# A change to a kernel

A Trainium2 kernel in raw Bass. Each change is traced through the code before it is run; then its result is given, and at the end why.

## The inputs

From the reference program:

~~~python
D_MODEL = 1024
BATCH = 1
SEQ = 256
DEPTH = 2
HG_HEADS = 4
HG_W = D_MODEL // 4
HG_DK = HG_W // HG_HEADS
ML_HEADS = 4
ML_W = D_MODEL // 4
ML_DH = ML_W // ML_HEADS
FX_HEADS = 8
FX_W = D_MODEL // 2
FX_DH = FX_W // FX_HEADS
D_MIX = HG_W + ML_W + FX_W
SPLIT_SIZES = (HG_W, HG_W, HG_W, HG_W, ML_W, ML_W, ML_W, ML_HEADS, ML_HEADS, ML_W, FX_W, FX_W, FX_W, FX_HEADS)
D_IN = 4 * HG_W + 4 * ML_W + 2 * ML_HEADS + 3 * FX_W + FX_HEADS
CONV_K = 4
CHUNK = 64
Q_BLOCK = 128
D_FF = ((8 * D_MODEL // 3 + 127) // 128) * 128
N_EXPERTS = 8
TOP_K = 2
D_FF_EXPERT = 7 * D_MODEL // 2
EXPERT_BLOCK = 256
N_DENSE = (DEPTH + 1) // 2
N_MOE = DEPTH // 2
EPS = 1e-6
kernel_name = "hymba_style_hgrn2_mlstm_fox_moe"
_drawn_inputs = setup_inputs
def setup_inputs(seed: int = 0) -> dict:
    key = jax.random.key(seed)
    ks = jax.random.split(key, 24)
    f32 = jnp.float32
    def nrm(k, shape, scale):
        return jax.random.normal(k, shape, f32) * scale
    return {
        "x": nrm(ks[0], (BATCH, SEQ, D_MODEL), 1.0),
        "attn_norm": 1.0 + nrm(ks[1], (DEPTH, D_MODEL), 0.02),
        "w_in": nrm(ks[2], (DEPTH, D_MODEL, D_IN), D_MODEL ** -0.5),
        "hgrn_lb": nrm(ks[3], (DEPTH, HG_W), 0.5),
        "hgrn_norm": 1.0 + nrm(ks[4], (DEPTH, HG_W), 0.02),
        "mlstm_conv": nrm(ks[5], (DEPTH, CONV_K, 2 * ML_W), CONV_K ** -0.5),
        "mlstm_b_i": nrm(ks[6], (DEPTH, ML_HEADS), 0.1),
        "mlstm_b_f": jnp.linspace(3.0, 6.0, ML_HEADS, dtype=f32)[None, :] + nrm(ks[7], (DEPTH, ML_HEADS), 0.1),
        "mlstm_norm": 1.0 + nrm(ks[8], (DEPTH, ML_W), 0.02),
        "fox_b_f": jnp.linspace(1.0, 6.0, FX_HEADS, dtype=f32)[None, :] + nrm(ks[9], (DEPTH, FX_HEADS), 0.1),
        "w_out": nrm(ks[10], (DEPTH, D_MIX, D_MODEL), D_MIX ** -0.5),
        "ffn_norm": 1.0 + nrm(ks[11], (DEPTH, D_MODEL), 0.02),
        "dense_w_gate": nrm(ks[12], (N_DENSE, D_MODEL, D_FF), D_MODEL ** -0.5),
        "dense_w_up": nrm(ks[13], (N_DENSE, D_MODEL, D_FF), D_MODEL ** -0.5),
        "dense_w_down": nrm(ks[14], (N_DENSE, D_FF, D_MODEL), D_FF ** -0.5),
        "router": nrm(ks[15], (N_MOE, D_MODEL, N_EXPERTS), D_MODEL ** -0.5),
        "moe_w_gate": nrm(ks[16], (N_MOE, N_EXPERTS, D_MODEL, D_FF_EXPERT), D_MODEL ** -0.5),
        "moe_w_up": nrm(ks[17], (N_MOE, N_EXPERTS, D_MODEL, D_FF_EXPERT), D_MODEL ** -0.5),
        "moe_w_down": nrm(ks[18], (N_MOE, N_EXPERTS, D_FF_EXPERT, D_MODEL), D_FF_EXPERT ** -0.5),
        "final_norm": 1.0 + nrm(ks[19], (D_MODEL,), 0.02),
    }
def setup_inputs(seed=0):
    import zlib
    import numpy as np
    out = dict(_drawn_inputs(seed))
    spreads = {}
    factors = {'hgrn_norm': 7.991,
     'mlstm_b_i': 64.0,
     'mlstm_norm': 4.786,
     'final_norm': 22.561,
     'ffn_norm': 2.864}
    for name, (base, spread) in spreads.items():
        noise = np.random.default_rng([zlib.crc32(name.encode()), seed]).standard_normal(out[name].shape)
        drawn = base * np.exp(spread * noise) if base else spread * noise
        out[name] = __import__('jax').numpy.asarray(drawn.astype(out[name].dtype))
    for name, factor in factors.items():
        out[name] = (out[name] * factor).astype(out[name].dtype)
    return out
~~~

## The kernel

This version passes the check below. Parts that the changes do not touch are left out, as marked.

~~~python
from contextlib import ExitStack
import concourse.bass as bass
# ... lines 3 to 8 stand in the diff
AX = mybir.AxisListType
EPS = 1e-6
BIG = 1e30
BANK = 512
def kernel_body(nc, x, attn_norm, w_in, hgrn_lb, hgrn_norm, mlstm_conv, mlstm_b_i,
# ... lines 14 to 16 left out
    _, SEQ, D = x.shape
    DEPTH = w_in.shape[0]
    T = SEQ // P
    KD = D // P
    HW = hgrn_norm.shape[1]
    FW = D - 2 * HW
    DH = 64
    NH = HW // DH
# ... lines 25 to 27 left out
    NE = router.shape[2]
# ... lines 29 to 38 left out
    SLABS = [[(HF0, HW), (HQ0, HW)], [(MQ0, 2 * HW)], [(FQ0, FW)], [(FK0, FW)], [(FV0, FW)],
             [(MV0, HW), (MO0, HW)], [(HI0, 2 * HW)]]
    FEATURE_MAJOR = [True, True, True, True, False, False, False]
    NHALF = 2 * len(SLABS)
    STEPS = NHALF - 2
# ... lines 44 to 60 stand in the diff
            return ctx.enter_context(nc.sbuf_tensor(name, shape, dt))
        def sem(name):
            return ctx.enter_context(nc.semaphore(name))
        ps = [ctx.enter_context(nc.psum_tensor(f"bank{i}", [P, BANK], F32)) for i in range(8)]
# ... lines 65 to 72 stand in the diff
        PT = last_slot[:, 3072:4096]
        OM = last_slot[:, 0:1024].rearrange("p (t h d) -> p t h d", t=T, h=2 * NH)
        SQ = last_slot[:, 1024:2048].rearrange("p (t h d) -> p t h d", t=T, h=2 * NH)
# ... lines 76 to 98 stand in the diff
        MM = sb("MM", [P, 2 * P])
        LM = sb("LM", [P, 8, P])
        SEL = sb("SEL", [NH, NH, P])
        mhalf = sb("mhalf", [P, 2 * NH])
        PR = sb("PR", [68, P])
        PC = sb("PC", [P, 68])
# ... lines 105 to 108 left out
        LB = sb("LB", [P, 5, 2])
# ... lines 110 to 120 left out
        PCa = PC[:, 0:16].rearrange("p (l c) -> p l c", l=DEPTH)
        PCf = PC[:, 16:32].rearrange("p (l c) -> p l c", l=DEPTH)
        PCc = PC[:, 32:64].rearrange("p (l j c) -> p l j c", l=DEPTH, j=CK)
# ... lines 124 to 149 stand in the diff
        s_prT = sem("param_rows_turned")
        s_pc = sem("param_cols_ready")
        s_lb = sem("lower_bound_steps")
# ... lines 153 to 157 left out
        s_xt = sem("normalised_turned")
        s_hT = sem("hT_ready")
        s_res = sem("residual_added")
# ... lines 161 to 189 left out
        s_S = sem("attn_scores")
# ... lines 191 to 222 left out
        s_lg = sem("router_logits")
        s_rt = sem("routing_steps")
        s_rx = sem("routing_exp")
        s_rk = sem("routing_ranks")
# ... lines 227 to 243 stand in the diff
        s_gi = sem("mlstm_g_turned")
        s_fr = sem("residual_final")
# ... lines 246 to 251 stand in the diff
        RT_DIFF = RT_CHOSEN + 1
        block = ctx.enter_context(nc.Block())
        @block.sync
        def _(sp):
            sp.dma_start(X[:, :, :], x[0].rearrange("(t p) d -> p t d", p=P)).then_inc(s_x, 16)
            sp.dma_start(PR[0:16, :], attn_norm.rearrange("l (c p) -> (l c) p", p=P)).then_inc(s_par, 16)
            sp.dma_start(PR[16:32, :], ffn_norm.rearrange("l (c p) -> (l c) p", p=P)).then_inc(s_par, 16)
            sp.dma_start(PR[32:64, :], mlstm_conv.rearrange("l j (c p) -> (l j c) p", p=P)).then_inc(s_par, 16)
            sp.dma_start(PR[64:68, :], hgrn_lb.rearrange("l (c p) -> (l c) p", p=P)).then_inc(s_par, 16)
            for l in range(DEPTH):
                for src, c0, n in ((mlstm_b_i, 0, NH), (mlstm_b_f, NH, NH), (fox_b_f, 2 * NH, NFH)):
                    sp.dma_start(GB[:, l, c0:c0 + n], src[l:l + 1, :].to_broadcast([P, n])).then_inc(s_par, 16)
                wi = w_in[l].rearrange("(k p) n -> p k n", p=P)
                sp.dma_start(WG[:, l, :, 0:2 * NH], wi[:, :, MI0:MI0 + 2 * NH]).then_inc(s_par, 16)
                sp.dma_start(WG[:, l, :, 2 * NH:16], wi[:, :, FF0:FF0 + NFH]).then_inc(s_par, 16)
            def slot(s, k, n):
                return ring[:, s * SLOT:s * SLOT + k * n].rearrange("p (k n) -> p k n", k=k)
            released = {}
            def claim(u):
                if u - RING in released:
                    sp.wait_ge(*released[u - RING])
                return u % RING
            def columns(u, w, pieces):
                s, at = claim(u), 0
# ... lines 276 to 281 left out
            def rows(u, w, r0, n):
                s = claim(u)
                sp.dma_start(slot(s, n // P, D), w[r0:r0 + n, :].rearrange("(j p) n -> p j n", p=P))\
                    .then_inc(w_loaded[s], LOADED)
            for l in range(DEPTH):
                u = unit_base[l]
                for i, pieces in enumerate(SLABS):
                    columns(u + i, w_in[l], pieces)
                    released[u + i] = (s_pp, NHALF * l + 2 * i + 2)
                    if l == 0 and i == 0:
                        for ll in range(DEPTH):
                            sp.dma_start(HNG[:, ll, 0:HW], hgrn_norm[ll:ll + 1, :].to_broadcast([P, HW])).then_inc(s_par, 16)
                            sp.dma_start(HNG[:, ll, HW:], mlstm_norm[ll:ll + 1, :].to_broadcast([P, HW])).then_inc(s_par, 16)
                        sp.dma_start(RW[:, :, :], router[0].rearrange("(k p) e -> p k e", p=P)).then_inc(s_par, 16)
# ... lines 296 to 300 left out
                if l == 0:
                    for c0, n in DCH:
                        columns(u, dense_w_gate[0], [(c0, n)])
                        columns(u + 1, dense_w_up[0], [(c0, n)])
                        rows(u + 2, dense_w_down[0], c0, n)
                        blocks = (c0 + n) // P
# ... lines 307 to 337 stand in the diff
            sp.wait_ge(s_lg, 1)
            sp.dma_start(fgain, final_norm.rearrange("(a d) -> a d", a=1).to_broadcast([P, D])).then_inc(s_fg, 16)
            for t in range(T):
                sp.wait_ge(s_fin, t + 1)
                sp.dma_start(out[0, t * P:(t + 1) * P, :], XN[:, t, :]).then_inc(s_out, 16)
            sp.wait_ge(s_out, 16 * T)
        @block.gpsimd
        def _(pool):
# ... lines 346 to 350 left out
            def select(ap, op, pattern, base, mult, fill):
                pool.wait_ge(s_cst, n[0])
                done(pool.affine_select(out=ap, in_=ap, compare_op=op, fill=fill, base=base,
                                        pattern=pattern, channel_multiplier=mult))
# ... lines 355 to 390 left out
            for l in range(DEPTH):
# ... lines 392 to 395 left out
                for k in range(1, LEVELS):
# ... lines 397 to 402 left out
                    pool.tensor_tensor(KDk[:, k % 2, :], HK[:, :], DX[:, k % 2, :], ALU.mult).then_inc(s_kd, 1)
                pool.wait_ge(s_gr, l + 1)
                pool.tensor_scalar(G2[:, :, NH:, :], G2[:, :, NH:, :], 0.5, 0.5, ALU.mult, ALU.add).then_inc(s_g2, 1)
                pool.wait_ge(s_g2, 2 * l + 1)
                g2 = G2[:, :, :, :].rearrange("p t h d -> p t (h d)")
                pool.tensor_tensor(g2, g2, HNG[:, l, :].unsqueeze(1).to_broadcast([P, T, 2 * HW]), ALU.mult).then_inc(s_g2, 1)
                for t in range(T):
                    pool.wait_ge(s_hs, T * l + t + 1)
                    pool.tensor_scalar(hs[:, 1, t, :], hs[:, 0, t, :], 1.0 / DH, EPS, ALU.mult, ALU.add).then_inc(s_hr0, 1)
# ... lines 412 to 417 stand in the diff
        def _(act):
            def square_sums(i):
                if i == 0:
                    act.wait_ge(s_x, 16)
# ... lines 422 to 429 stand in the diff
                b = ps[i % 2]
                two = b[:, :].rearrange("p (c t) -> p c t", c=2)
                t = i % 2
                if i == 0:
                    act.copy(FZ, b[:, :]).then_inc(s_pe, 1)
                elif i == 1:
                    act.copy(HQ[:, :], b[:, :]).then_inc(s_pe, 1)
                elif i in (2, 3):
                    act.wait_ge(s_pad, l + 1)
                    act.copy(MR[:, 2 * t:2 * t + 2, CK - 1:], two).then_inc(s_pe, 1)
                elif i in (4, 5):
                    act.mul(FQ[:, 2 * t:2 * t + 2, :], two, SCALE).then_inc(s_pe, 1)
                elif i in (6, 7):
                    act.copy(FK[:, 2 * t:2 * t + 2, :], two).then_inc(s_pe, 1)
                elif i in (8, 9):
                    act.copy(FV[:, t, :], b[:, :]).then_inc(s_pe, 1)
                elif i in (10, 11):
                    act.copy(VM[:, t, :, 0:DH], b[:, 0:HW].rearrange("p (h d) -> p h d", h=NH))
                    act.copy(G2[:, t, NH:, :], b[:, HW:].rearrange("p (h d) -> p h d", h=NH)).then_inc(s_pe, 1)
# ... lines 449 to 489 left out
            for l in range(DEPTH):
# ... lines 491 to 501 left out
                else:
                    for c in range(2):
                        ins = act.activation(HK[:, 256 * c:256 * c + 256], NK[:, 256 * c:256 * c + 256], ACT.Exp,
                                             scale=-1.0, bias=LB[:, 3, c:c + 1])
# ... lines 506 to 531 left out
                act.activation(G2[:, :, NH:, :], G2[:, :, NH:, :], ACT.Tanh, scale=0.5).then_inc(s_gr, 1)
                act.wait_ge(s_ho, l + 1)
                act.copy(OM[:, :, 0:NH, :], ps[0][:, :].rearrange("p (t h d) -> p t h d", t=T, h=NH)).then_inc(s_oc, 1)
# ... lines 535 to 543 left out
                act.copy(mixT[:, 0:4, 0:P], ps[3][:, :].rearrange("p (c t) -> p c t", c=4)).then_inc(s_me, 1)
                square_sums(2 * l + 1)
                if l == 0:
                    for i in range(DFF // P):
                        act.wait_ge(s_gu, i + 1)
# ... lines 549 to 575 stand in the diff
        def _(dve):
            def bc(ap, shape):
                return ap.to_broadcast(shape)
            def normalise(i):
                dve.wait_ge(s_rms, i + 1)
                for t in range(T):
                    dve.tensor_scalar(XN[:, t, :], X[:, t, :], st[:, i, 1, t:t + 1], None, ALU.mult).then_inc(s_xn, 1)
            def turned(i, gain):
                for b in range(4):
                    t, c = b // 2, 4 * (b % 2)
                    dve.wait_ge(s_xt, 4 * i + b + 1)
                    dve.tensor_tensor(hT[:, c:c + 4, t * P:(t + 1) * P], ps[b][:, :].rearrange("p (c t) -> p c t", c=4),
                                      bc(gain[:, c:c + 4].unsqueeze(2), [P, 4, P]), ALU.mult).then_inc(s_hT, 1)
            def add_residual(ready):
                for n in range(2):
                    for t in range(T):
                        ready(n, t)
                        xs = X[:, t, n * BANK:(n + 1) * BANK]
                        dve.tensor_tensor(xs, xs, ps[4 + 2 * n + t][:, :], ALU.add).then_inc(s_res, 1)
# ... lines 595 to 667 left out
            for l in range(DEPTH):
# ... lines 669 to 747 left out
                for t in range(T):
# ... lines 749 to 754 left out
                    dve.tensor_tensor(OM[:, t, NH:, :], ps[1 + t][:, 0:NH * 65].rearrange("p (h e) -> p h e", h=NH)[:, :, 0:DH],
                                      bc(dn[:, 1, t, :].unsqueeze(2), [P, NH, DH]), ALU.mult).then_inc(s_oh, 1)
                for t in range(T):
                    dve.wait_ge(s_sq, T * l + t + 1)
                    dve.tensor_reduce(hs[:, 0, t, :], SQ[:, t, :, :], AX.X, ALU.add).then_inc(s_hs, 1)
                for t in range(T):
                    dve.wait_ge(s_hr, T * l + t + 1)
                    dve.wait_ge(s_oh, T * (l + 1))
                    dve.tensor_tensor(OM[:, t, :, :], OM[:, t, :, :], bc(hs[:, 1, t, :].unsqueeze(2), [P, 2 * NH, DH]),
                                      ALU.mult).then_inc(s_on, 1)
                    dve.wait_ge(s_on, T * l + t + 1)
                    dve.wait_ge(s_g2, 2 * l + 2)
                    dve.tensor_tensor(OM[:, t, :, :], OM[:, t, :, :], G2[:, t, :, :], ALU.mult).then_inc(s_og, 1)
                dve.wait_ge(s_mt, T * l + 2)
                dve.tensor_copy(mixT[:, 0:4, P:SEQ], ps[0][:, :].rearrange("p (c t) -> p c t", c=4)).then_inc(s_me1, 1)
                add_residual(lambda n, t: dve.wait_ge(s_wo, 4 * l + 2 * n + t + 1))
                normalise(2 * l + 1)
                turned(2 * l + 1, PCf[:, l, :])
                if l == 0:
                    for i in range(DFF // P):
                        dve.wait_ge(s_sg, i + 1)
                        if i >= 4:
# ... lines 777 to 782 stand in the diff
                step[0] += 1
                dve.wait_ge(s_rt, step[0])
            def row(r):
                return RT[:, r, :].rearrange("p (t e) -> p t e", t=T)
            def top(src, eq, cs, first, v):
# ... lines 788 to 827 left out
            def by_job(dst, src):
                then(dve.tensor_tensor(oh[1], oh[0], bc(src.unsqueeze(1), full), ALU.mult))
                then(dve.tensor_reduce(dst, oh[1], AX.X, ALU.add))
            by_job(JB[:, 2, :], cidx[:, 1, :])
            then(dve.tensor_copy(jobs[:, 0:16], JB[:, 2, :]))
            dve.tensor_copy(jobs[:, 16:17], JB[:, 1, 15:16]).then_inc(s_jl, 1)
# ... lines 834 to 865 stand in the diff
            for t in range(T):
                dve.wait_ge(s_xn, 2 * (2 * DEPTH) + t + 1)
                dve.tensor_tensor(XN[:, t, :], XN[:, t, :], fgain, ALU.mult).then_inc(s_fin, 1)
        @block.tensor
        def _(pe):
            def turn(i):
                for b in range(4):
                    t, c0 = b // 2, 4 * (b % 2)
# ... lines 874 to 876 left out
                    ins.then_inc(s_xt, 1)
            def wslot(s, k, n):
                return ring[:, s * SLOT:s * SLOT + k * n].rearrange("p (k n) -> p k n", k=k)
            def unit(u, k, n):
                pe.wait_ge(w_loaded[u % RING], LOADED * (u // RING + 1))
                return wslot(u % RING, k, n)
            def project(l, i):
# ... lines 884 to 888 left out
                if FEATURE_MAJOR[s]:
                    for f in range(2):
                        c0 = (2 * (i % 2) + f) * P
# ... lines 892 to 922 left out
            def attn_scores(l, g):
                if g == 0:
                    pe.wait_ge(s_e0, 8 * (l + 1))
                    pe.wait_ge(s_pe, NHALF * l + 8)
                    pe.wait_ge(s_ls, 2 * l + 2)
                else:
                    pe.wait_ge(s_ex, 3 * l + g)
                heads = range(NFH) if g == 0 else range(4 * (g - 1), 4 * g)
                w, qt = (P, 0) if g == 0 else (SEQ, 1)
                for h in heads:
                    p, c = h % 2, h // 2
                    r = slice(DH * p, DH * p + DH)
                    o = ps[4 + p][:, (c * w) % BANK:(c * w) % BANK + w]
                    nlf = GA[:, 2, :, 2 * NH + h:2 * NH + h + 1]
                    pe.matmul(o, FQ[r, c, qt * P:(qt + 1) * P], FK[r, c, 0:w], start=True, stop=False)
                    if g:
                        pe.matmul(o[:, P:], nlf[:, 1, :].to_broadcast([P, P]), UO[:, 0:P], start=False, stop=False,
                                  skip_group_check=True)
                    pe.matmul(o[:, w - P:], ident[:, :], NM[:, :], start=False, stop=False, skip_group_check=True)
                    ins = pe.matmul(o, nlf[:, 0, :].to_broadcast([P, P]), UO[:, 0:w], start=False, stop=True)
                ins.then_inc(s_S, 1)
# ... lines 944 to 971 left out
            for l in range(DEPTH):
# ... lines 973 to 984 left out
                pe.matmul(ps[7][:, 36:40], UO[:, 0:P], GA[:, 1, 1, NH:2 * NH], start=False, stop=True).then_inc(s_cb, 1)
                for k in range(STEPS):
# ... lines 987 to 992 left out
                    if k == 2:
# ... lines 994 to 997 left out
                        for h in range(NH):
                            ins = pe.matmul(ps[4 + h // 2][:, (h % 2) * SEQ:(h % 2 + 1) * SEQ], SEL[:, h, :], gT[:, :],
                                            start=True, stop=True)
                        ins.then_inc(s_gb, 1)
                    if k < LEVELS:
# ... lines 1003 to 1013 stand in the diff
                        pe.wait_ge(s_lc, LEVELS * (l + 1))
                        for h in range(NH):
                            c, p = h // 2, h % 2
                            r = slice(DH * p, DH * p + DH)
                            ins = pe.matmul(ps[2 + p][:, c * SEQ:(c + 1) * SEQ], MC[r, 2 + c, 0:P], MC[r, c, :],
# ... lines 1019 to 1067 left out
                if l == 0:
                    NB = DFF // P
                    ub = len(SLABS) + 2
                    def down(i):
# ... lines 1072 to 1092 left out
                    down(NB - 2)
                    down(NB - 1)
            for t in range(T):
                for k in range(KD):
# ... lines 1097 to 1102 stand in the diff
            pe.matmul(ps[7][:, 40:48], UO[:, P:], m[0], start=True, stop=False)
# ... lines 1104 to 1166 stand in the diff
def kernel(**inputs):
    import numpy as _np
    import concourse.bacc as _bacc
# ... lines 1170 to 1177 left out
    shape = _np.shape(inputs['x'])
# ... lines 1179 to 1182 left out
~~~

## The check

Each version is built for the chip and then run in the instruction-level simulator with its race detector on. The run must end, and the outputs must be finite and agree with the reference within bounds. A version can fail by a data race, a semaphore race, a deadlock, NaN or inf, wrong values, a read of memory that it has not written, or a refusal by the build. The simulator fills memory that was never written with NaN and refuses most reads of bytes that still belong to an earlier tile.

## Change 1, to the kernel above

~~~diff
--- before.py
+++ after.py
@@ -3,6 +3,7 @@
 from concourse import mybir
 P = 128
 F32 = mybir.dt.float32
+F32R = mybir.dt.float32r
 I32 = mybir.dt.int32
 ALU = mybir.AluOpType
 ACT = mybir.ActivationFunctionType
@@ -44,17 +45,27 @@
     LEVELS = 9
     SLOT = KD * BANK
     RING = 6
-    ERING = RING + 1
     DCH = [(c, min(BANK, DFF - c)) for c in range(0, DFF, BANK)]
     ECH = [(c, BANK) for c in range(0, FE, BANK)]
     LAYER_UNITS = [len(SLABS) + 2 + 3 * len(DCH), len(SLABS) + 2]
     unit_base = [0, LAYER_UNITS[0]]
     UNITS = sum(LAYER_UNITS)
-    JOB_UNITS = 3 * len(ECH)
-    assert UNITS % RING == 0 and JOB_UNITS % ERING == 0
+    NCH = len(ECH)
+    ORDER = []
+    for c in range(NCH):
+        ORDER += [("gate", c, 0), ("gate", c, 1), ("up", c, 0), ("up", c, 1)]
+        if c:
+            ORDER += [("down", c - 1, 0), ("down", c - 1, 1)]
+    ORDER += [("down", NCH - 1, 0), ("down", NCH - 1, 1)]
+    AT = {piece: q for q, piece in enumerate(ORDER)}
+    NPC = len(ORDER)
+    PIECE = SLOT // 2
+    RAW = 7
+    SPLIT = 3
+    assert UNITS % RING == 0 and NPC % RAW == 0 and NPC % SPLIT == 0
     LOADED = 32
-    PER_JOB = JOB_UNITS // ERING
-    uses_before = [UNITS // RING] * RING + [0]
+    SHARED = 42240
+    MAXJOBS = NE + 2 * SEQ // (P + 1)
     NCAND = 2 * NE
     with ExitStack() as ctx:
         def sb(name, shape, dt=F32):
@@ -65,8 +76,19 @@
         X = sb("X", [P, T, D])
         XN = sb("XN", [P, T, D])
         hT = sb("hT", [P, KD, SEQ])
-        ring = sb("ring", [P, ERING * SLOT])
-        last_slot = ring[:, RING * SLOT:ERING * SLOT]
+        shared = -(-nc.sbuf_base // 32) * 32
+        sb("arena", [P, SHARED])
+        taken = {"layers": 0, "experts": 0}
+        def phase(which, name, shape, dt=F32):
+            at = taken[which]
+            n = 1
+            for d in shape[1:]:
+                n *= d
+            taken[which] = at + (n + 7) // 8 * 8
+            assert taken[which] <= SHARED, (which, name)
+            return nc.alloc_sbuf_tensor_at(name, shape, dt, offset=shared + 4 * at)
+        ring = phase("layers", "ring", [P, RING * SLOT])
+        last_slot = phase("layers", "attention", [P, 4096])
         FQ = last_slot[:, 0:1024].rearrange("p (c t) -> p c t", c=4)
         FK = last_slot[:, 1024:2048].rearrange("p (c t) -> p c t", c=4)
         FV = last_slot[:, 2048:3072].rearrange("p (t n) -> p t n", t=T)
@@ -76,23 +98,23 @@
         XNf = XN[:, :, :].rearrange("p t d -> p (t d)")
         FZ, TMP, LS, NK = (XNf[:, i * 512:(i + 1) * 512] for i in range(4))
         PP = [XNf[:, g * 1024:(g + 1) * 1024] for g in range(2)]
-        HQ = sb("HQ", [P, 512])
-        HK = sb("HK", [P, 512])
-        LF = sb("LF", [P, 512])
-        B = sb("B", [P, 512])
-        DX = sb("DX", [P, 2, 512])
-        QD = sb("QD", [P, 2, 512])
-        KDk = sb("KDk", [P, 2, 512])
-        SC = sb("SC", [P, 2, 4, P])
-        SX = sb("SX", [P, 2, 2, P])
-        HV = sb("HV", [P, T, HW])
-        MC = sb("MC", [P, 4, SEQ])
-        ER = sb("ER", [P, NH * 384])
+        HQ = phase("layers", "HQ", [P, 512])
+        HK = phase("layers", "HK", [P, 512])
+        LF = phase("layers", "LF", [P, 512])
+        B = phase("layers", "B", [P, 512])
+        DX = phase("layers", "DX", [P, 2, 512])
+        QD = phase("layers", "QD", [P, 2, 512])
+        KDk = phase("layers", "KDk", [P, 2, 512])
+        SC = phase("layers", "SC", [P, 2, 4, P])
+        SX = phase("layers", "SX", [P, 2, 2, P])
+        HV = phase("layers", "HV", [P, T, HW])
+        MC = phase("layers", "MC", [P, 4, SEQ])
+        ER = phase("layers", "ER", [P, NH * 384])
         MR = ER[:, 0:4 * (SEQ + 3)].rearrange("p (c t) -> p c t", c=4)
         E = ER[:, :].rearrange("p (c q n) -> p c q n", c=2, q=2)
-        VM = sb("VM", [P, T, NH, DH + 1])
-        G2 = sb("G2", [P, T, 2 * NH, DH])
-        mixT = sb("mixT", [P, KD, SEQ])
+        VM = phase("layers", "VM", [P, T, NH, DH + 1])
+        G2 = phase("layers", "G2", [P, T, 2 * NH, DH])
+        mixT = phase("layers", "mixT", [P, KD, SEQ])
         ident = sb("ident", [P, P])
         UO = sb("UO", [P, 2 * P])
         NM = sb("NM", [P, P])
@@ -124,26 +146,38 @@
         PCl = PC[:, 64:68].rearrange("p (l c) -> p l c", l=DEPTH)
         SG = [XNf[:, i * 256:(i + 1) * 256] for i in range(4)]
         HT = [XNf[:, 1024 + i * 256:1280 + i * 256] for i in range(4)]
-        xeT = MC[:, :, :].rearrange("p a b -> p (a b)").rearrange("p (c s) -> p c s", c=KD)
-        hid = [HV[:, :, :].rearrange("p a b -> p (a b)"), HQ[:, :]]
-        hidT = [HK[:, :], LF[:, :]]
-        ye = mixT[:, 0:4, :].rearrange("p a b -> p (a b)")
-        sil = [DX[:, 0, :], DX[:, 1, :]]
-        selS = mixT[:, 4, :].rearrange("p (t s) -> p t s", t=T)
-        selG = mixT[:, 5, :].rearrange("p (t s) -> p t s", t=T)
-        selGT = mixT[:, 6, :]
+        raw = phase("experts", "raw", [P, RAW, PIECE])
+        high = phase("experts", "high", [P, SPLIT, PIECE], F32R)
+        low = phase("experts", "low", [P, SPLIT, PIECE], F32R)
+        XGh = phase("experts", "XGh", [P, T, D], F32R)
+        XGl = phase("experts", "XGl", [P, T, D], F32R)
+        egain = phase("experts", "egain", [P, D])
+        xeh = phase("experts", "xeh", [P, KD, P], F32R)
+        xel = phase("experts", "xel", [P, KD, P], F32R)
+        sil = phase("experts", "sil", [P, 2, BANK])
+        hid = phase("experts", "hid", [P, 2, BANK])
+        hdh = phase("experts", "hdh", [P, 2, BANK], F32R)
+        hdl = phase("experts", "hdl", [P, 2, BANK], F32R)
+        yeh = phase("experts", "yeh", [P, D], F32R)
+        yel = phase("experts", "yel", [P, D], F32R)
+        selS = phase("experts", "selS", [P, T, P])
+        selR = phase("experts", "selR", [P, T, P], F32R)
+        selT = phase("experts", "selT", [P, SEQ], F32R)
+        gcol = phase("experts", "gcol", [P, T])
+        gslot = phase("experts", "gslot", [P, 1])
         fgain = hT[:, 0:4, :].rearrange("p a b -> p (a b)")
         iota = sb("iota", [P, P])
         cidx = sb("cidx", [P, 2, 16])
-        RT = sb("RT", [P, 12, 16])
+        RT = phase("experts", "RT", [P, 12, 16])
         RV = sb("RV", [P, 8, T])
-        RC = sb("RC", [P, 4, T, 16])
-        OH = QD[:, 0, :].rearrange("p (i n) -> p i n", i=2)
+        RC = phase("experts", "RC", [P, 4, T, 16])
+        OH = phase("experts", "OH", [P, 2, 256])
         JB = sb("JB", [P, 5, 16])
         jobs = sb("jobs", [P, 32], I32)
         s_x = sem("x_loaded")
         s_par = sem("params_loaded")
-        w_loaded = [sem(f"slot{i}_loaded") for i in range(ERING)]
+        w_loaded = [sem(f"slot{i}_loaded") for i in range(RING)]
+        raw_loaded = [sem(f"raw{i}_loaded") for i in range(RAW)]
         s_fg = sem("final_gain_loaded")
         s_out = sem("out_stored")
         s_cst = sem("consts_ready")
@@ -227,17 +261,25 @@
         s_jl = sem("job_list")
         s_sel = sem("job_selection")
         s_gx = sem("job_gathered")
-        s_xe = sem("job_tokens")
-        s_sgT = sem("job_selection_turned")
-        s_sgc = sem("job_selection_copied")
-        s_eg = sem("expert_gate")
-        s_eu = sem("expert_up")
+        s_sT = sem("job_selection_turned")
+        s_sTc = sem("job_selection_copied")
+        s_eg0 = sem("expert_gain_loaded")
+        s_xg = sem("tokens_with_gain")
+        s_xgh = sem("tokens_high")
+        s_xgl = sem("tokens_low")
+        s_hi = sem("piece_high")
+        s_lo = sem("piece_low")
+        s_used = sem("piece_used")
+        s_xh = sem("job_tokens_high")
+        s_xl = sem("job_tokens_low")
         s_es = sem("expert_silu")
         s_eh = sem("expert_hidden")
         s_et = sem("expert_hidden_turned")
-        s_ec = sem("expert_hidden_copied")
-        s_ed = sem("expert_down")
-        s_ey = sem("expert_out_copied")
+        s_hh = sem("expert_hidden_high")
+        s_hl = sem("expert_hidden_low")
+        s_yz = sem("expert_out_cleared")
+        s_yh = sem("expert_out_high")
+        s_yl = sem("expert_out_low")
         s_cz = sem("expert_combined")
         s_ca = sem("expert_added")
         s_me1 = sem("mix_turned_copied_tile1")
@@ -246,6 +288,10 @@
         s_fin = sem("final_scaled")
         def halves(ap, k):
             return ap.rearrange("p (n m) -> p n m", m=2 ** k)
+        def nth_piece(j, q):
+            return NPC * j + q + 1
+        def nth_use(j, q):
+            return NPC * j + q + 1 + SPLIT
         consts = []
         NPAR = 16 * (4 + 5 * DEPTH + 2 * DEPTH + 1)
         RT_CHOSEN = 13
@@ -307,31 +353,30 @@
                         released[u] = released[u + 1] = (s_gu, blocks)
                         released[u + 2] = (s_dd, blocks)
                         u += 3
-            def job_released(i, j):
-                sp.wait_ge((s_eg, s_eu, s_ed)[i % 3], j * len(ECH) + i // 3 + 1)
             def job(j, e):
-                for i in range(JOB_UNITS):
-                    s = i % ERING
-                    c0, n = ECH[i // 3]
-                    if i >= ERING:
-                        job_released(i - ERING, j)
-                    elif not isinstance(j, int):
-                        job_released(i + JOB_UNITS - ERING, j - 1)
-                    elif s < RING:
-                        claim(UNITS + s)
+                for q, (kind, c, h) in enumerate(ORDER):
+                    c0, n = ECH[c]
+                    if q >= RAW or not isinstance(j, int):
+                        sp.wait_ge(s_lo, nth_piece(j, q - RAW))
                     else:
+                        claim(UNITS + q // 2)
+                    if kind == "down":
+                        m = n // 2
+                        src = moe_w_down[0, bass.ds(e, 1), c0 + h * m:c0 + (h + 1) * m, :]
+                        k = m // P
+                    else:
+                        m = D // 2
+                        w = moe_w_gate if kind == "gate" else moe_w_up
+                        src = w[0, bass.ds(e, 1), h * m:(h + 1) * m, c0:c0 + n]
+                        k = m // P
+                    sp.dma_start(raw[:, q % RAW, :].rearrange("p (k n) -> p k n", k=k),
+                                 src.rearrange("o (k p) n -> p (o k) n", p=P)).then_inc(raw_loaded[q % RAW], 16)
+                    if isinstance(j, int) and q == RAW - 1:
                         sp.wait_ge(s_res, 12)
-                    if i % 3 < 2:
-                        w = (moe_w_gate, moe_w_up)[i % 3]
-                        src = w[0, bass.ds(e, 1), :, c0:c0 + n].rearrange("o (k p) n -> p (o k) n", p=P)
-                        dst = slot(s, KD, n)
-                    else:
-                        src = moe_w_down[0, bass.ds(e, 1), c0:c0 + n, :].rearrange("o (j p) n -> p (o j) n", p=P)
-                        dst = slot(s, n // P, D)
-                    sp.dma_start(dst, src).then_inc(w_loaded[s], LOADED)
+                        sp.dma_start(egain[:, :], ffn_norm[DEPTH - 1:DEPTH, :].to_broadcast([P, D])).then_inc(s_eg0, 16)
             job(0, 0)
             sp.wait_ge(s_jl, 1)
-            njobs = sp.value_load(jobs[0:1, 16:17], min_val=2, max_val=NCAND)
+            njobs = sp.value_load(jobs[0:1, 16:17], min_val=2, max_val=MAXJOBS)
             with sp.Fori(1, njobs) as j:
                 e = sp.value_load(jobs[0:1, bass.ds(j, 1)], min_val=0, max_val=NE - 1)
                 job(j, e)
@@ -412,6 +457,10 @@
                     pool.wait_ge(s_hr0, T * l + t + 1)
                     pool.tensor_tensor(hs[:, 1, t, :], hs[:, 1, t, :], mhalf[:, :], ALU.pow).then_inc(s_hr, 1)
                 inv_rms(2 * l + 1)
+            pool.wait_ge(s_eg0, 16)
+            for t in range(T):
+                pool.wait_ge(s_xt, 4 * (2 * DEPTH - 1) + 2 * t + 2)
+                pool.tensor_tensor(XN[:, t, :], XN[:, t, :], egain[:, :], ALU.mult).then_inc(s_xg, 1)
             inv_rms(2 * DEPTH)
         NCONST = consts[0]
         @block.scalar
@@ -422,8 +471,6 @@
                 elif i < 2 * DEPTH:
                     act.wait_ge(s_res, 4 * i)
                 for t in range(T):
-                    if i == 2 * DEPTH:
-                        pass
                     act.activation(XN[:, t, :], X[:, t, :], ACT.Square, accum_out=st[:, i, 0, t:t + 1]).then_inc(s_ss, 1)
             def evacuate(l, i):
                 act.wait_ge(s_pp, NHALF * l + i + 1)
@@ -549,27 +596,50 @@
                         if i >= 4:
                             act.wait_ge(s_ht, i - 3)
                         act.activation(SG[i % 4], ps[i % 4][:, 0:SEQ], ACT.Silu).then_inc(s_sg, 1)
+            def tokens_high(j):
+                for b in range(2):
+                    act.wait_ge(s_gx, 2 * j + b + 1)
+                    act.copy(xeh[:, 4 * b:4 * b + 4, :], ps[2 + b][:, :].rearrange("p (c s) -> p c s", c=4)).then_inc(s_xh, 1)
+            def out_high(j):
+                act.wait_ge(s_sTc, j + 1)
+                for n in range(2):
+                    act.activation(yeh[:, n * BANK:(n + 1) * BANK], ps[4 + n][:, :], ACT.Copy,
+                                   scale=gslot[:, 0:1]).then_inc(s_yh, 1)
+            for t in range(T):
+                act.wait_ge(s_xg, t + 1)
+                act.copy(XGh[:, t, :], XN[:, t, :]).then_inc(s_xgh, 1)
             act.wait_ge(s_rt, RT_DIFF)
             act.activation(RV[:, 3, :], RV[:, 2, :], ACT.Exp).then_inc(s_rx, 1)
+            tokens_high(0)
             act.wait_ge(s_jl, 1)
-            njobs = act.value_load(jobs[0:1, 16:17], min_val=2, max_val=NCAND)
-            NCH = len(ECH)
+            njobs = act.value_load(jobs[0:1, 16:17], min_val=2, max_val=MAXJOBS)
             with act.Fori(0, njobs) as j:
-                act.wait_ge(s_sgT, j + 1)
-                act.copy(selGT, ps[4][:, 0:SEQ]).then_inc(s_sgc, 1)
-                for c in range(NCH):
-                    act.wait_ge(s_eg, j * NCH + c + 1)
-                    if c >= 2:
-                        act.wait_ge(s_eh, j * NCH + c - 1)
-                    act.activation(sil[c % 2], ps[2 * (c % 2)][:, :], ACT.Silu).then_inc(s_es, 1)
-                    if c >= 1:
-                        act.wait_ge(s_et, j * NCH + c)
-                        act.copy(hidT[(c - 1) % 2], ps[6][:, :]).then_inc(s_ec, 1)
-                act.wait_ge(s_et, j * NCH + NCH)
-                act.copy(hidT[(NCH - 1) % 2], ps[6][:, :]).then_inc(s_ec, 1)
-                for n in range(2):
-                    act.wait_ge(s_ed, j * NCH + NCH)
-                    act.copy(ye[:, n * BANK:(n + 1) * BANK], ps[4 + n][:, :]).then_inc(s_ey, 1)
+                for q in range(NPC):
+                    act.wait_ge(raw_loaded[q % RAW], 16 * (NPC // RAW) * j + 16 * (q // RAW + 1))
+                    act.wait_ge(s_used, nth_use(j, q - SPLIT))
+                    act.copy(high[:, q % SPLIT, :], raw[:, q % RAW, :]).then_inc(s_hi, 1)
+                    p = q - (SPLIT - 1)
+                    if q == SPLIT - 1:
+                        act.wait_ge(s_used, nth_use(j, -1))
+                        out_high(j)
+                    if q == 9:
+                        act.wait_ge(s_sT, j + 1)
+                        act.copy(gslot[:, :], ps[7][:, SEQ:SEQ + 1])
+                        act.copy(selT[:, :], ps[7][:, 0:SEQ]).then_inc(s_sTc, 1)
+                    if p >= 0 and ORDER[p][0] == "gate" and ORDER[p][2] == 1:
+                        c = ORDER[p][1]
+                        act.wait_ge(s_used, nth_use(j, p))
+                        if c >= 2:
+                            act.wait_ge(s_eh, NCH * j + c - 1)
+                        act.activation(sil[:, c % 2, :], ps[2 * (c % 2)][:, :], ACT.Silu).then_inc(s_es, 1)
+                        if c:
+                            act.wait_ge(s_et, NCH * j + c)
+                            act.copy(hdh[:, (c - 1) % 2, :], ps[6][:, :]).then_inc(s_hh, 1)
+                act.wait_ge(s_et, NCH * j + NCH)
+                act.copy(hdh[:, (NCH - 1) % 2, :], ps[6][:, :]).then_inc(s_hh, 1)
+                tokens_high(j + 1)
+            act.wait_ge(s_used, nth_use(njobs - 1, NPC - 1))
+            out_high(njobs)
             act.wait_ge(s_fr, 1)
             square_sums(2 * DEPTH)
         @block.vector
@@ -777,6 +847,9 @@
                             dve.wait_ge(s_dd, i - 3)
                         dve.tensor_tensor(HT[i % 4], SG[i % 4], ps[i % 4][:, SEQ:2 * SEQ], ALU.mult).then_inc(s_ht, 1)
                     add_residual(lambda n, t: dve.wait_ge(s_dd, DFF // P))
+            for t in range(T):
+                dve.wait_ge(s_xgh, t + 1)
+                dve.tensor_tensor(XGl[:, t, :], XN[:, t, :], XGh[:, t, :].bitcast(F32), ALU.subtract).then_inc(s_xgl, 1)
             step = [0]
             def then(ins):
                 ins.then_inc(s_rt, 1)
@@ -834,32 +907,68 @@
             for q in range(2):
                 for t in range(T):
                     by_job(RC[:, 2 + q, t, :], RC[:, q, t, :])
+            def select(j):
+                for t in range(T):
+                    slot_of = RC[:, 2, t, bass.ds(j, 1)]
+                    dve.tensor_scalar(selS[:, t, :], iota[:, :], slot_of, None, ALU.is_equal)
+                    dve.tensor_scalar(selR[:, t, :], iota[:, :], slot_of, None, ALU.is_equal)
+                    ins = dve.tensor_copy(gcol[:, t:t + 1], RC[:, 3, t, bass.ds(j, 1)])
+                ins.then_inc(s_sel, 1)
+            def tokens_low(j):
+                for b in range(2):
+                    dve.wait_ge(s_xh, 2 * j + b + 1)
+                    dve.tensor_tensor(xel[:, 4 * b:4 * b + 4, :], ps[2 + b][:, :].rearrange("p (c s) -> p c s", c=4),
+                                      xeh[:, 4 * b:4 * b + 4, :].bitcast(F32), ALU.subtract).then_inc(s_xl, 1)
+            def out_low(j):
+                for n in range(2):
+                    dve.wait_ge(s_yh, 2 * j + n + 1)
+                    v = slice(n * BANK, (n + 1) * BANK)
+                    dve.scalar_tensor_tensor(out=yel[:, v], in0=ps[4 + n][:, :], scalar=gslot[:, 0:1],
+                                             in1=yeh[:, v].bitcast(F32), op0=ALU.mult, op1=ALU.subtract).then_inc(s_yl, 1)
+            def add_results(j, i):
+                n, t = i // 2, i % 2
+                dve.wait_ge(s_cz, 4 * j + i + 1)
+                xs = X[:, t, n * BANK:(n + 1) * BANK]
+                dve.tensor_tensor(xs, xs, ps[7][:, :], ALU.add).then_inc(s_ca, 1)
+            def hidden_low(j, c):
+                dve.wait_ge(s_hh, NCH * j + c + 1)
+                dve.tensor_tensor(hdl[:, c % 2, :], ps[6][:, :], hdh[:, c % 2, :].bitcast(F32), ALU.subtract).then_inc(s_hl, 1)
+            dve.memset(gslot[:, :], 0.0)
+            dve.memset(selT[:, :].bitcast(F32), 0.0).then_inc(s_sTc, 1)
+            dve.wait_ge(s_rt, step[0])
+            select(0)
+            tokens_low(0)
             dve.wait_ge(s_jl, 1)
-            njobs = dve.value_load(jobs[0:1, 16:17], min_val=2, max_val=NCAND)
-            NCH = len(ECH)
+            njobs = dve.value_load(jobs[0:1, 16:17], min_val=2, max_val=MAXJOBS)
             with dve.Fori(0, njobs) as j:
-                dve.wait_ge(s_ca, 4 * j)
-                for t in range(T):
-                    slot_of = RC[:, 2, t, bass.ds(j, 1)]
-                    gate_of = RC[:, 3, t, bass.ds(j, 1)]
-                    dve.tensor_scalar(selS[:, t, :], iota[:, :], slot_of, None, ALU.is_equal)
-                    ins = dve.tensor_scalar(selG[:, t, :], iota[:, :], slot_of, gate_of, ALU.is_equal, ALU.mult)
-                ins.then_inc(s_sel, 1)
-                for b in range(2):
-                    dve.wait_ge(s_gx, 2 * j + b + 1)
-                    dve.tensor_tensor(xeT[:, 4 * b:4 * b + 4, :], ps[6 + b][:, :].rearrange("p (c s) -> p c s", c=4),
-                                      bc(PCf[:, 1, 4 * b:4 * b + 4].unsqueeze(2), [P, 4, P]), ALU.mult).then_inc(s_xe, 1)
-                for c in range(NCH):
-                    dve.wait_ge(s_es, j * NCH + c + 1)
-                    dve.wait_ge(s_eu, j * NCH + c + 1)
-                    if c >= 2:
-                        dve.wait_ge(s_et, j * NCH + c - 1)
-                    dve.tensor_tensor(hid[c % 2], sil[c % 2], ps[2 * (c % 2) + 1][:, :], ALU.mult).then_inc(s_eh, 1)
-                for n in range(2):
-                    for t in range(T):
-                        dve.wait_ge(s_cz, 4 * j + 2 * n + t + 1)
-                        xs = X[:, t, n * BANK:(n + 1) * BANK]
-                        dve.tensor_tensor(xs, xs, ps[2 * n + t][:, :], ALU.add).then_inc(s_ca, 1)
+                for q in range(NPC):
+                    dve.wait_ge(s_hi, nth_piece(j, q))
+                    dve.tensor_tensor(low[:, q % SPLIT, :], raw[:, q % RAW, :], high[:, q % SPLIT, :].bitcast(F32),
+                                      ALU.subtract).then_inc(s_lo, 1)
+                    p = q - (SPLIT - 1)
+                    if q == SPLIT - 1:
+                        out_low(j)
+                    if 0 <= p - 1 < 4:
+                        add_results(j, p - 1)
+                    if q == 20:
+                        dve.wait_ge(s_sT, j + 1)
+                        select(j + 1)
+                    if p >= 0 and ORDER[p][2] == 1:
+                        kind, c, _ = ORDER[p]
+                        if kind == "gate" and c:
+                            hidden_low(j, c - 1)
+                        if kind == "up":
+                            dve.wait_ge(s_es, NCH * j + c + 1)
+                            dve.wait_ge(s_used, nth_use(j, p))
+                            if c >= 2:
+                                dve.wait_ge(s_et, NCH * j + c - 1)
+                            dve.tensor_tensor(hid[:, c % 2, :], sil[:, c % 2, :], ps[2 * (c % 2) + 1][:, :], ALU.mult)\
+                                .then_inc(s_eh, 1)
+                hidden_low(j, NCH - 1)
+                tokens_low(j + 1)
+            out_low(njobs)
+            for i in range(4):
+                add_results(njobs, i)
             dve.memset(RV[:, 7, :], 0.0).then_inc(s_fr, 1)
             normalise(2 * DEPTH)
             dve.wait_ge(s_fg, 16)
@@ -1003,11 +1112,9 @@
                         level(l, k)
                     if k >= 9:
                         attn_apply(l, k - 9)
-                    if 7 <= k < 10:
-                        attn_scores(l, k - 7) if k == 7 else None
                     if 8 <= k < 11:
                         attn_turn(l, k - 8)
-                    if 8 <= k < 10:
+                    if 7 <= k < 10:
                         attn_scores(l, k - 7)
                     if k == 10:
                         pe.wait_ge(s_mc, l + 1)
@@ -1097,6 +1204,8 @@
                     ins = pe.matmul(ps[7][:, t * NE:(t + 1) * NE], hT[:, k, t * P:(t + 1) * P], RW[:, k, :],
                                     start=(k == 0), stop=(k == KD - 1))
             ins.then_inc(s_lg, 1)
+            pe.wait_ge(s_res, 12)
+            pe.matmul(ps[7][:, 64:66], ident[:, :], UO[:, 0:2], start=True, stop=True).then_inc(s_used, SPLIT)
             pe.wait_ge(s_rt, RT_CHOSEN)
             m = [RT[:, 10, t * NE:(t + 1) * NE] for t in range(T)]
             pe.matmul(ps[7][:, 32:40], UO[:, 0:P], m[0], start=True, stop=True)
@@ -1104,63 +1213,84 @@
             pe.matmul(ps[7][:, 40:48], UO[:, 0:P], m[1], start=False, stop=True)
             pe.matmul(ps[7][:, 48:56], UO[:, P:], m[0], start=True, stop=False)
             pe.matmul(ps[7][:, 48:56], UO[:, P:], m[1], start=False, stop=True).then_inc(s_rk, 1)
-            pe.wait_ge(s_jl, 1)
-            njobs = pe.value_load(jobs[0:1, 16:17], min_val=2, max_val=NCAND)
-            NCH = len(ECH)
-            with pe.Fori(0, njobs) as j:
-                def expert_unit(i, k, n):
-                    s = i % ERING
-                    pe.wait_ge(w_loaded[s], j * (PER_JOB * LOADED) + LOADED * (uses_before[s] + i // ERING + 1))
-                    return wslot(s, k, n)
-                def turn_hidden(c):
-                    pe.wait_ge(s_eh, j * NCH + c + 1)
-                    if c:
-                        pe.wait_ge(s_ec, j * NCH + c)
-                    for b in range(4):
-                        ins = pe.transpose(ps[6][:, b * P:(b + 1) * P], hid[c % 2][:, b * P:(b + 1) * P], ident[:, :])
-                    ins.then_inc(s_et, 1)
-                def expert_down(c):
-                    w = expert_unit(3 * c + 2, 4, D)
-                    pe.wait_ge(s_ec, j * NCH + c + 1)
-                    for b in range(4):
-                        for n in range(2):
-                            ins = pe.matmul(ps[4 + n][:, :], hidT[c % 2][:, b * P:(b + 1) * P], w[:, b, n * BANK:(n + 1) * BANK],
-                                            start=(c == 0 and b == 0), stop=(c == NCH - 1 and b == 3))
-                    ins.then_inc(s_ed, 1)
+            def gather(j):
                 pe.wait_ge(s_sel, j + 1)
                 for b in range(2):
                     for c in range(4):
+                        v = slice((4 * b + c) * P, (4 * b + c + 1) * P)
+                        for i, (g, t) in enumerate(((XGh, 0), (XGh, 1), (XGl, 0), (XGl, 1))):
+                            ins = pe.matmul(ps[2 + b][:, c * P:(c + 1) * P], g[:, t, v], selR[:, t, :],
+                                            start=(i == 0), stop=(i == 3))
+                    ins.then_inc(s_gx, 1)
+            def combine(j, i):
+                n, t = i // 2, i % 2
+                if i == 0:
+                    pe.wait_ge(s_yl, 2 * j + 2)
+                    pe.wait_ge(s_sTc, j + 1)
+                else:
+                    pe.wait_ge(s_ca, 4 * j + i)
+                st_ = selT[:, t * P:(t + 1) * P]
+                pe.matmul(ps[7][:, :], st_, yeh[:, n * BANK:(n + 1) * BANK], start=True, stop=False)
+                pe.matmul(ps[7][:, :], st_, yel[:, n * BANK:(n + 1) * BANK], start=False, stop=True).then_inc(s_cz, 1)
+            pe.wait_ge(s_xgl, T)
+            gather(0)
+            pe.wait_ge(s_jl, 1)
+            njobs = pe.value_load(jobs[0:1, 16:17], min_val=2, max_val=MAXJOBS)
+            with pe.Fori(0, njobs) as j:
+                def three(o, xh, xl, wh, wl, first, last):
+                    pe.matmul(o, xh, wh, start=first, stop=False)
+                    pe.matmul(o, xh, wl, start=False, stop=False)
+                    return pe.matmul(o, xl, wh, start=False, stop=last)
+                def turn_hidden(c):
+                    pe.wait_ge(s_eh, NCH * j + c + 1)
+                    if c:
+                        pe.wait_ge(s_hl, NCH * j + c)
+                    for b in range(4):
+                        ins = pe.transpose(ps[6][:, b * P:(b + 1) * P], hid[:, c % 2, b * P:(b + 1) * P], ident[:, :])
+                    ins.then_inc(s_et, 1)
+                for q, (kind, c, h) in enumerate(ORDER):
+                    if q == AT["down", NCH - 1, 0]:
+                        turn_hidden(NCH - 1)
+                        gather(j + 1)
+                    if (kind, h) == ("gate", 0):
+                        if c == 0:
+                            pe.wait_ge(s_xl, 2 * j + 2)
+                        elif c >= 2:
+                            pe.wait_ge(s_eh, NCH * j + c - 1)
+                    if (kind, h) == ("down", 0):
+                        if c == 0:
+                            pe.wait_ge(s_yl, 2 * j + 2)
+                        pe.wait_ge(s_hl, NCH * j + c + 1)
+                    pe.wait_ge(s_lo, nth_piece(j, q))
+                    hi, lo = high[:, q % SPLIT, :], low[:, q % SPLIT, :]
+                    if kind == "down":
+                        for b in range(2):
+                            bb_ = 2 * h + b
+                            v = slice(bb_ * P, (bb_ + 1) * P)
+                            for n in range(2):
+                                w = slice(b * D + n * BANK, b * D + (n + 1) * BANK)
+                                ins = three(ps[4 + n][:, :], hdh[:, c % 2, v], hdl[:, c % 2, v], hi[:, w], lo[:, w],
+                                            c == 0 and bb_ == 0, c == NCH - 1 and bb_ == 3)
+                    else:
+                        o = ps[2 * (c % 2) + (kind == "up")][:, :]
+                        for k in range(4):
+                            w = slice(k * BANK, (k + 1) * BANK)
+                            ins = three(o, xeh[:, 4 * h + k, :], xel[:, 4 * h + k, :], hi[:, w], lo[:, w],
+                                        h == 0 and k == 0, h == 1 and k == 3)
+                    ins.then_inc(s_used, 1)
+                    if 1 <= q < 5:
+                        combine(j, q - 1)
+                    if q == 6:
+                        pe.wait_ge(s_ca, 4 * j + 4)
                         for t in range(T):
-                            ins = pe.matmul(ps[6 + b][:, c * P:(c + 1) * P], XN[:, t, (4 * b + c) * P:(4 * b + c + 1) * P],
-                                            selS[:, t, :], start=(t == 0), stop=(t == T - 1))
-                    ins.then_inc(s_gx, 1)
-                for t in range(T):
-                    ins = pe.transpose(ps[4][:, t * P:(t + 1) * P], selG[:, t, :], ident[:, :])
-                ins.then_inc(s_sgT, 1)
-                pe.wait_ge(s_xe, 2 * j + 2)
-                for c in range(NCH):
-                    for r in range(2):
-                        w = expert_unit(3 * c + r, KD, BANK)
-                        if r == 0 and c >= 2:
-                            pe.wait_ge(s_eh, j * NCH + c - 1)
-                        for k in range(KD):
-                            ins = pe.matmul(ps[2 * (c % 2) + r][:, :], xeT[:, k, :], w[:, k, :],
-                                            start=(k == 0), stop=(k == KD - 1))
-                        ins.then_inc((s_eg, s_eu)[r], 1)
-                        if c:
-                            if r == 0:
-                                turn_hidden(c - 1)
-                            else:
-                                if c == 1:
-                                    pe.wait_ge(s_sgc, j + 1)
-                                expert_down(c - 1)
-                turn_hidden(NCH - 1)
-                expert_down(NCH - 1)
-                for n in range(2):
-                    pe.wait_ge(s_ey, 2 * j + n + 1)
-                    for t in range(T):
-                        pe.matmul(ps[2 * n + t][:, :], selGT[:, t * P:(t + 1) * P], ye[:, n * BANK:(n + 1) * BANK],
-                                  start=True, stop=True).then_inc(s_cz, 1)
+                            pe.transpose(ps[7][:, t * P:(t + 1) * P], selS[:, t, :], ident[:, :])
+                        for t in range(T):
+                            ins = pe.matmul(ps[7][:, SEQ:SEQ + 1], selS[:, t, :], gcol[:, t:t + 1], start=(t == 0), stop=(t == T - 1))
+                        ins.then_inc(s_sT, 1)
+                    if (kind, h) == ("gate", 1) and c:
+                        turn_hidden(c - 1)
+            for i in range(4):
+                combine(njobs, i)
 _INS = ['x', 'attn_norm', 'w_in', 'hgrn_lb', 'hgrn_norm', 'mlstm_conv', 'mlstm_b_i', 'mlstm_b_f', 'mlstm_norm',
         'fox_b_f', 'w_out', 'ffn_norm', 'dense_w_gate', 'dense_w_up', 'dense_w_down', 'router', 'moe_w_gate',
         'moe_w_up', 'moe_w_down', 'final_norm']
~~~

### Trace

1. Hunks in order.
- Adds `F32R`.
- Constants: `ERING` goes; `ORDER` has 42 pieces (NCH = 3584/512 = 7), `PIECE` 2048, `RAW` 7, `SPLIT` 3, `SHARED` 42240, `MAXJOBS` 8 + 512//129 = 11.
- `arena`, with `phase()` placing two aliased tensor sets on it; `ring` and `attention` go to "layers".
- `HQ` to `mixT` go to "layers".
- New "experts" tensors `raw`, `high`, `low`, `XGh`, `XGl`, `egain` to `gslot`, `RT`, `RC`, `OH`.
- New semaphores; `nth_piece`, `nth_use`.
- SP `job`: half-unit loads into `raw`, the `egain` load.
- Pool: `XN *= egain`, `s_xg`.
- ACT: `XGh`, `tokens_high`, `out_high`, new loop.
- DVE: `XGl`, `select`, low parts, memsets of `gslot` and `selT`, new loop.
- PE: `attn_scores` condition merged; seed matmul into `ps[7][:, 64:66]`; `gather`, `combine`, `three`.

2. Arena sums, in elements. Layers: ring 24576, attention 4096, four of 512 = 2048, three of 1024 = 3072, SC 1024, SX 512, HV 512, MC 1024, ER 1536, VM 520, G2 1024, mixT 2048: 41992 ≤ 42240. Experts: raw 0–14336, high to 20480, low to 26624, XGh to 28672, XGl to 30720, egain to 31744, xeh/xel to 33792, sil, hid, hdh, hdl to 37888, yeh 37888–38912, yel 38912–39936, selS, selR, selT to 40704, gcol 8, gslot 8, RT 192, RC 128, OH 512: 41552. Both asserts hold. The arena is 168960 bytes against the former 45064 elements (7·4096 + 16392) plus RT and RC, so total use shrinks.

3. Aliases in layers coordinates: G2 sits at 38920–39944, VM at 38400–38920, ER at 36864–38400, mixT at 39944–41992. So `yeh` overlays ER/VM, `yel` overlays VM/G2, `selS` to `OH` overlay mixT, `XGh` overlays attention/HQ, `egain` overlays DX.

4. Early `raw` loads. Job 0, q = 0..6 use `claim(UNITS + q // 2)`. UNITS = (9 + 18) + 9 = 36, a multiple of 6. raw q spans 2048q..2048q+2048, inside ring slot q//2, and `claim` waits on `released[30 + q//2]`. The slot matches. Whether units 30–33 are all in `released` is partly in lines 296–300, left out. `egain` loads after `s_res ≥ 12` (three `add_residual` of 4), which follows layer 1's output projection. DX is dead by then.

5. `high`/`low`/`XGh` first writes. `high` (ring slots 3–4) waits `s_used ≥ nth_use(0, -3)` = 1, met by the seed matmul's +3, issued after `pe.wait_ge(s_res, 12)`. `XGh` follows `s_xg`, which follows `s_eg0`, hence `s_res ≥ 12`. Pool's write of XN waits `s_xt ≥ 12 + 2t + 2` = 14, 16: turn 3 has read tile t. DVE reads XN after `s_xgh`. This chain is ordered.

6. Is the seed matmul safe in bank 7? It is issued straight after the logits' `s_lg` increment; `s_res ≥ 12` already holds. DVE routing reads `ps[7][:, 0:16]` after `s_lg`, presumably in lines 788–827, left out. The Trainium skill's "PSUM — Partial Sum Buffer" states that two engines on one bank and quadrant collide even at disjoint columns. No printed wait separates the write at 64:66 from that read. The same +3 jump on `s_used` meets waits 1, 2, 3 with one increment, which is unambiguous. A possible conflict, whose other side is not printed.

7. Who writes `yeh` and `yel` before their first read? In trip j = 0, at q = 2, ACT waits `s_used ≥ nth_use(0, -1)` = 3 and calls `out_high(0)`, which waits `s_sTc ≥ 1` (the `selT` memset) and reads `ps[4 + n]` times `gslot`. `gslot` is 0; ps[4], ps[5] hold layer 1's finite output projection, already added. So `yeh` = 0 and `yel` = 0·ps − 0 = 0. Both are written under their own names, so the unused `s_yz` costs nothing. `combine(0, ·)` adds zero. The `gslot` memset carries no increment of its own; the signal rides on the next DVE instruction, the `selT` memset. DVE's queue is strict FIFO, so this is probably accepted as ordered.

8. The memsets themselves. `gslot` and `selT` overlay mixT, last read by PE before `s_wo`; DVE's `add_residual` waited on it. `selT[:, :].bitcast(F32)` is then read as an F32R stationary operand in `combine(0, ·)`: its producer wrote plain fp32. Every other F32R operand is written with an F32R output. Whether the build demands an F32R-rounded producer, the Trainium skill does not say. The question stays open.

9. `gslot` in the loop. ACT writes it at q = 9 after `s_sT ≥ j+1`, which follows PE's wait `s_ca ≥ 4j+4`, after DVE's `out_low(j)`. ACT's own read in `out_high(j)` incremented `s_yh`, which that chain waited on. The next read `out_high(j+1)` waits `s_sTc ≥ j+2`, raised by the `selT` copy that follows. DVE's `out_low` follows through `s_yh`. Ordered, given FIFO completion on ACT.

10. Bank 7 group at q = 6: two transposes, then matmuls into column 256 with `start=(t == 0)`; clearing bits leaves transposed data intact. The following `combine(j+1, 0)` does not wait `s_ca`, but waits `s_sTc ≥ j+2`, after ACT's read of the bank. At j = 0, `combine(0, 0)` follows `s_yl`, after routing's reads on DVE.

11. Piece ring. SP for q ≥ 7 waits `s_lo ≥ 42j + q − 6`; low follows high, so both readers of `raw` are done. `raw_loaded` target 96j + 16(q//7 + 1): six uses per job, 96. ACT q waits use q−3. ORDER: g00 g01 u00 u01 g10 g11 u10 u11 d00 d01 g20. PE `combine(0,0)` after q=1 needs `s_yl` from DVE q=2, needing `s_hi` 3, `s_used ≥ 3`: met. `combine(j, 1)` after q=2 needs `add_results(0)` at DVE q=3, needing high 3, use 0: met. Down 0 (q=8) needs `hidden_low(0)` at DVE q=7, needing `s_hh` at ACT q=7 after `s_et`, turned after PE q=5, needing `s_eh` at DVE q=5: met. Tail: g61 = 35, u61 = 37, d50, d51 = 38, 39, d60 = 40. `turn_hidden(6)` needs `s_eh` at DVE q=39, after high 39 needing use 36: met. DVE low 41 needs high 41, needing use 38: met. `hidden_low(6)` follows. No cycle.

12. `gather(j+1)` writes ps[2], ps[3], last used by chunk 5; `turn_hidden(6)` waited `s_eh` past it. Next writes of ps[2] (gate 1) follow `s_xl`. `select(j+1)` reads `RC` column up to njobs ≤ 11 < 16. It rewrites `selS` and `gcol` after `s_sT`, and `selR` after `gather(j)`, earlier on PE. ACT `tokens_high` and DVE `tokens_low` on one bank: DVE b waits `s_xh`, so they are serial per bank. Silu of chunk c ≥ 2 overwriting `sil` waits `s_eh`.

13. End. `square_sums(4)` writes XN after `s_fr`. `normalise(4)` raises `s_xn`. `out_high(njobs)` waits use 41 of the last job. The `attn_scores` merge moves nothing relative to `attn_turn`: k=7 has no turn.

14. Weighing. No printed line gives a certain fault. The riskiest new access is the seed write to bank 7, whose reader is unprinted, then the F32R legality of the `selT` memset. The aliased first writes of `high`, `low` and `XGh` close on `s_res ≥ 12`, and `yeh`/`yel` close on the zeroed `gslot`. The forecast is a pass, with a race or a build refusal as the main risks.

Verdict before the run: it passes the check (chance of passing: 42 in 100).

### Result

The version failed with a data race.

~~~text
PsumBankConflict: PSUM bank conflict (core 0): DVE READ(bank7) and the earlier PE WRITE(bank7) both use PSUM bank 7, partitions 0-31, and nothing orders them: the earlier instruction is PE instruction #1416 and engine DVE is only synchronized with PE instructions through #1415.
Prior Instruction I-4197 :  PE Matmult out=[dt.float32@bank7_set+64:[[512, 128], [1, 2]]] in=[dt.float32@UO_set:[[256, 128], [1, 2]], dt.float32@ident_set:[[128, 128], [1, 128]]] start_tensor_calc=True stop_tensor_calc=True tile_size=(128, 128) tile_position=(0, 0)  update:S[piece_used]+=3
Current Instruction I-2015 : DVE TensorCopy wait:S[router_logits]>=1 out=[dt.float32@RT_85_set:[[192, 128], [1, 16]]] in=[dt.float32@bank7_set:[[512, 128], [1, 16]]]  update:S[routing_steps]++1
~~~

## Trying a fix

Step 6 found this conflict. The earlier write, I-4197, is the seed matmul into `ps[7][:, 64:66]`. The reader, I-2015, copies columns 0 to 15 after `router_logits` reaches 1, which covers PE only through #1415. Kept in bank 7 behind the `router_logits` increment, the seed has to follow that read, which `s_rt` confirms.

~~~diff
--- before.py
+++ after.py
@@ -1206,6 +1206,6 @@
             ins.then_inc(s_lg, 1)
             pe.wait_ge(s_res, 12)
+            pe.wait_ge(s_rt, RT_CHOSEN)
             pe.matmul(ps[7][:, 64:66], ident[:, :], UO[:, 0:2], start=True, stop=True).then_inc(s_used, SPLIT)
-            pe.wait_ge(s_rt, RT_CHOSEN)
             m = [RT[:, 10, t * NE:(t + 1) * NE] for t in range(T)]
             pe.matmul(ps[7][:, 32:40], UO[:, 0:P], m[0], start=True, stop=True)
~~~

The DVE copy raises `s_rt` itself, so 13 steps place it before the moved seed. The next DVE read of bank 7 likely waits for `s_rk`, raised by a later PE matmul, which covers the seed. ACT first needs `s_used` after `s_jl`, so no cycle arises, and the counts stay the same. The remaining risk is a fault in the job loop that this stop hid: an aliased tensor, a piece count or the values. A pass is likelier than not. Chance of passing: 77 in 100.

The patched version passed the check.

The run confirms that the wait on `s_rt` orders the seed behind the DVE copy; no chip run was made. The patch cures the fault: the write and the read no longer share bank 7 unordered. The seed now waits for 13 routing steps, but ACT's printed uses of `s_used` already stand behind `RT_DIFF`, so no printed overlap is given up. The forecast's wait for `s_rk` guessed at left-out lines.

## Why change 1 failed

The deciding rule is from the Trainium skill's "PSUM — Partial Sum Buffer": two engines may not use one bank and quadrant at once, even at disjoint columns. Before the change, the next printed PE write to that bank stood behind `pe.wait_ge(s_rt, RT_CHOSEN)`. A chip is exposed too: where the accesses overlap in time, the page gives a `PSUM_COLLISION` error and mostly wrong read data, here the router logits (not run).

The trace in hindsight. Step 6 found the pair and the rule, then closed on "A possible conflict, whose other side is not printed", and step 14 forecast a pass. It treated the unprinted reader as possibly ordered. The printed code argues against that: logits leave bank 7 only through ACT or DVE, PE waits on `s_rt` only after the seed, and the seed raises only `s_used`, whose printed waits all follow routing.

Step 2 miscounted: `HQ` to `mixT` total 13320, not 16392. The former sum is 41992 + 192 + 128 = 42312 against 42240, a saving of 72 elements. Step 3's "`XGh` overlays attention/HQ" is false: `XGh` (26624–28672) overlays `attention` only, and `XGl` overlays `HQ` to `B`. Its "`selS` to `OH` overlay mixT" misses that `selS` starts at 39936, on the last 8 elements of `G2`. Step 4 left open whether units 30–33 are in `released`; layer 1's seven slabs are units 27–33, all set by the printed `released[u + i]`. Step 8's `selT` memset also stands in the patched version, which the build accepted.

To carry over. When a matmul is added, even one that only raises a semaphore, check its PSUM bank: if it follows the increment that releases that bank to VectorE or ScalarE, it needs an order with that reader (for example a wait on the reader, or a wait by the reader that covers the added matmul), a free bank, or quadrants of the bank that the reader does not touch. Other columns of the same bank and quadrant are not enough.
